# A change to a kernel

A Trainium2 kernel in Tile for eight cores. Each change is traced through the code before it is run; then its result is given, and at the end why.

## The inputs

From the reference program:

~~~python
D_MODEL = 1024
BATCH = 1
SEQ = 1024
DEPTH = 1
DEC_BATCH = 1
DEC_SEQ = 1024
PAST_LEN = 128
D_CONV = D_MODEL
CONV_WIDTH = 3
GLA_HEADS = 4
GLA_DK = D_MODEL // 2
GLA_DV = D_MODEL
HEAD_K = GLA_DK // GLA_HEADS
HEAD_V = GLA_DV // GLA_HEADS
GATE_RANK = 16
GATE_TEMP = 16.0
CHUNK = 64
EPS = 1e-6
SPLIT_SIZES = (D_CONV, D_CONV, D_CONV, D_CONV,
               GLA_DK, GLA_DK, GLA_DV, GLA_DV,
               GATE_RANK, GATE_RANK,
               D_MODEL, D_MODEL)
N_IN = sum(SPLIT_SIZES)
kernel_name = 'hybrid_conv_gla_bidir_encoder'
_drawn_inputs = setup_float32
def setup_float32(seed: int = 0) -> dict:
    key = jax.random.key(0)
    ks = jax.random.split(key, 24)
    f32 = jnp.float32
    nrm = lambda k, shape, s: jax.random.normal(k, shape, f32) * s
    return {
        'x_prompt': nrm(ks[0], (BATCH, SEQ, D_MODEL), 1.0),
        'x_sample': nrm(ks[1], (DEC_BATCH, DEC_SEQ, D_MODEL), 1.0),
        'c_prompt': nrm(ks[2], (BATCH, D_MODEL), 1.0),
        'c_sample': nrm(ks[3], (DEC_BATCH, D_MODEL), 1.0),
        'w_ada': nrm(ks[4], (DEPTH, D_MODEL, 3 * D_MODEL), 0.5 * D_MODEL ** -0.5),
        'b_ada': nrm(ks[5], (DEPTH, 3 * D_MODEL), 0.02),
        'norm_g': 1.0 + nrm(ks[6], (DEPTH, D_MODEL), 0.02),
        'w_in': nrm(ks[7], (DEPTH, D_MODEL, N_IN), D_MODEL ** -0.5),
        'conv_w': nrm(ks[8], (DEPTH, CONV_WIDTH, D_CONV), CONV_WIDTH ** -0.5),
        'conv_b': nrm(ks[9], (DEPTH, D_CONV), 0.02),
        'w_gate_f': nrm(ks[10], (DEPTH, GATE_RANK, GLA_DK), GATE_RANK ** -0.5),
        'b_gate_f': 1.0 + nrm(ks[11], (DEPTH, GLA_DK), 0.5),
        'w_gate_b': nrm(ks[12], (DEPTH, GATE_RANK, GLA_DK), GATE_RANK ** -0.5),
        'b_gate_b': 1.0 + nrm(ks[13], (DEPTH, GLA_DK), 0.5),
        'gla_norm_g': 1.0 + nrm(ks[14], (DEPTH, GLA_DV), 0.02),
        'w_a_out': nrm(ks[15], (DEPTH, D_CONV, D_MODEL), D_CONV ** -0.5),
        'w_b_out': nrm(ks[16], (DEPTH, GLA_DV, D_MODEL), GLA_DV ** -0.5),
        'w_out': nrm(ks[17], (DEPTH, D_MODEL, D_MODEL), D_MODEL ** -0.5),
        'final_norm_g': 1.0 + nrm(ks[18], (D_MODEL,), 0.02),
    }
def setup_float32(seed=0):
    import zlib
    import numpy as np
    out = dict(_drawn_inputs(seed))
    spreads = {}
    factors = {'b_ada': 3.341,
     'norm_g': 7.175,
     'conv_b': 64.0,
     'w_gate_b': 28.408,
     'gla_norm_g': 64.0,
     'final_norm_g': 8.321,
     'w_gate_f': 8.0,
     'b_gate_f': 8.0,
     'b_gate_b': 8.0,
     'w_b_out': 2.79}
    for name, (base, spread) in spreads.items():
        noise = np.random.default_rng([zlib.crc32(name.encode()), seed]).standard_normal(out[name].shape)
        drawn = base * np.exp(spread * noise) if base else spread * noise
        out[name] = __import__('jax').numpy.asarray(drawn.astype(out[name].dtype))
    for name, factor in factors.items():
        out[name] = (out[name] * factor).astype(out[name].dtype)
    return out
def setup_inputs():
    return {k: jnp.asarray(v).astype(jnp.bfloat16) for k, v in setup_float32(0).items()}
~~~

## The kernel

This version passes the check below.

~~~python
import concourse.bass as bass
from concourse import mybir
from concourse.masks import make_identity
F32 = mybir.dt.float32
BF = mybir.dt.bfloat16
I32 = mybir.dt.int32
ACTF = mybir.ActivationFunctionType
OP = mybir.AluOpType
ALL = [list(range(8))]
EPS = 1e-6
def input_shard_spec():
    h4 = ("core_b", "hbm")
    r8 = ("core_a", "core_b", "hbm")
    return {
        "w_ada": (None, None, r8),
        "b_ada": (None, r8),
        "conv_w": (None, None, h4),
        "conv_b": (None, h4),
        "w_gate_f": (None, None, h4),
        "b_gate_f": (None, h4),
        "w_gate_b": (None, None, h4),
        "b_gate_b": (None, h4),
        "gla_norm_g": (None, h4),
    }
def fap(tile_ap, off, dims):
    return bass.AP(tile_ap.tensor, tile_ap.offset + off, [list(tile_ap.ap[0])] + [list(d) for d in dims])
def kernel(tc, ins, outs):
    nc = tc.nc
    pid = nc.partition_id()
    head = pid % 4
    from contextlib import ExitStack
    with ExitStack() as es:
        rg = es.enter_context(tc.tile_pool(name="rg", bufs=1))
        sb = es.enter_context(tc.tile_pool(name="sb", bufs=1))
        wk = es.enter_context(tc.tile_pool(name="wk", bufs=2))
        psum = es.enter_context(tc.tile_pool(name="psum", bufs=1, space=bass.MemoryType.PSUM))
        def pp():
            return psum.tile([128, 512], F32, name="pp", tag="pp", bufs=3)
        def lv(dt=F32, shape=None):
            return psum.tile(shape or [128, 512], dt, name="lv", tag="lv", bufs=3)
        def tp():
            return psum.tile([128, 512], F32, name="tp", tag="tp", bufs=2)
        V, S, G, T = nc.vector, nc.scalar, nc.gpsimd, nc.tensor
        crow = sb.tile([16, 128], BF, name="crow")
        bada = sb.tile([3, 128], BF, name="bada")
        nc.sync.dma_start(out=crow[0:8, :], in_=ins["c_prompt"][0].rearrange("(k p) -> k p", p=128))
        nc.scalar.dma_start(out=crow[8:16, :], in_=ins["c_sample"][0].rearrange("(k p) -> k p", p=128))
        wada = rg.tile([128, 8, 384], BF, name="wada", offset=104 * 1024)
        nc.scalar.dma_start(out=wada[:], in_=ins["w_ada"][0].rearrange("(k p) c -> p k c", p=128))
        nc.sync.dma_start(out=bada[:], in_=ins["b_ada"][0].rearrange("(k p) -> k p", p=128))
        rng = sb.tile([8, 128], BF, name="rng")
        rows = sb.tile([12, 128], BF, name="rows")
        dep = mybir.DependencyInfo(mybir.DependencyClass.Sync, mybir.DependencyReason.DATA)
        xa = rg.tile([128, 8, 1024], BF, name="xa", offset=0)
        xdma = []
        def xload(q, after=None):
            src = [ins[n][0].rearrange("(j p) d -> p j d", p=128)[:, 2 * q:2 * q + 2, :]
                   for n in ("x_prompt", "x_sample")]
            a = nc.sync.dma_start(out=xa[:, 2 * q:2 * q + 2, :], in_=src[0], cond=pid < 4)
            b = nc.sync.dma_start(out=xa[:, 2 * q:2 * q + 2, :], in_=src[1], cond=pid >= 4)
            tc.declare_no_dep(b.ins, a.ins, reason="exactly one of the two runs")
            xdma.append(a)
            for d in (a, b) if after is not None else ():
                tc.add_manual_dep(d.ins, after.ins.name, dep, reason="the modulation goes first")
        win = ins["w_in"][0].rearrange("(k p) c -> p k c", p=128)
        def wload(name, width, parts, eng, off, after=None):
            t = rg.tile([128, 8, width], BF, name=name, offset=off * 1024)
            c = 0
            for base, w in parts:
                d = eng.dma_start(out=t[:, :, c:c + w], in_=win[:, :, bass.ds(head * w + base, w)])
                if after is not None:
                    tc.add_manual_dep(d.ins, after.ins.name, dep, reason="the modulation goes first")
                c += w
            return t
        def wfull(name, off):
            t = rg.tile([128, 8, 1024], BF, name=name, offset=off * 1024)
            v = ins[name][0].rearrange("(k p) c -> p k c", p=128)
            for i in range(2):
                nc.sync.dma_start(out=t[:, 4 * i:4 * i + 4, :], in_=v[:, 4 * i:4 * i + 4, :])
            return t
        xload(0)
        xload(1)
        nc.sync.dma_start(out=rng[:], in_=ins["norm_g"][0].rearrange("(k p) -> k p", p=128))
        wg32 = sb.tile([32, 2, 128], BF, name="wg32")
        wlr = sb.tile([128, 8, 32], BF, name="wlr")
        ms = sb.tile([128, 8], F32, name="ms")
        rs = sb.tile([128, 8], F32, name="rs")
        hT = rg.tile([128, 8, 1024], BF, name="hT", offset=32768)
        eps = sb.tile([128, 1], F32, name="eps")
        vec = sb.tile([128, 23], F32, name="vec")
        def after_x(rd, q):
            tc.add_manual_dep(rd.ins, xdma[q].ins.name, dep, reason="x")
        def stats(q):
            j = 2 * q
            junk = rg.tile([128, 1024], BF, name="junk", offset=(24 + 2 * (q % 2)) * 1024)
            after_x(S.activation(junk[:], xa[:, j, :], ACTF.Square, scale=1.0 / 32, accum_out=ms[:, j:j + 1]), q)
            st = sb.tile([128, 2, 6], F32, name=f"st{q}")
            for h in range(2):
                after_x(V.bn_stats(st[:, h, :], xa[:, j + 1, 512 * h:512 * h + 512]), q)
            ag_ = sb.tile([128, 2], F32, name=f"ag{q}")
            V.bn_aggr(ag_[:], st[:])
            V.scalar_tensor_tensor(ms[:, j + 1:j + 2], ag_[:, 0:1], ag_[:, 0:1], ag_[:, 1:2], OP.mult, OP.add)
        def rsq(q):
            S.activation(rs[:, 2 * q:2 * q + 2], ms[:, 2 * q:2 * q + 2], ACTF.Abs_reciprocal_sqrt, bias=eps[:])
        def normed(j, eng):
            xn = rg.tile([128, 1024], BF, name=f"xn{j}", offset=(88 + 2 * j) * 1024)
            after_x(eng.tensor_scalar(xn[:], xa[:, j, :], rs[:, j:j + 1], None, OP.mult), j // 2)
            return xn
        def transposed(pts, i, xn):
            for k in range(8):
                T.transpose(pts[k // 2][:, k % 2, i * 128:(i + 1) * 128], xn[:, k * 128:(k + 1) * 128], idb[:])
        def evac(pts, hf):
            for k in (0, 2, 1, 3, 6, 7, 4, 5):
                dst = hT[:, k, hf * 512:hf * 512 + 512]
                if k in (2, 3, 7):
                    S.activation(dst, pts[k // 2][:, k % 2, :], ACTF.Identity, bias=shf[:, k:k + 1], scale=gsc[:, k:k + 1])
                else:
                    V.tensor_scalar(dst, pts[k // 2][:, k % 2, :], gsc[:, k:k + 1], shf[:, k:k + 1], OP.mult, OP.add)
        def proj(w, c0, hf):
            p = pp()
            for k in range(8):
                T.matmul(p[:], lhsT=w[:, k, c0:c0 + 128], rhs=hT[:, k, hf * 512:hf * 512 + 512],
                         start=k == 0, stop=k == 7)
            return p
        eg = rg.tile([128, 2, 1024], F32, name="eg", offset=65536)
        kq = rg.tile([128, 2, 1024], BF, name="kq", offset=73728)
        vt = sb.tile([128, 8, 512], BF, name="vt")
        nb = sb.tile([128, 2], F32, name="nb")
        wg = sb.tile([128, 2, 128], BF, name="wg")
        def lr_proj(hf):
            plr = pp()
            for i in range(2):
                for j in range(4):
                    k = j + 4 * i
                    T.matmul(plr[32 * j:32 * j + 32, :], lhsT=wlr[:, k, :], rhs=hT[:, k, hf * 512:hf * 512 + 512],
                             start=i == 0, stop=i == 1, tile_position=(0, 32 * j))
            lr = wk.tile([128, 512], BF, name="lr")
            V.tensor_copy(lr[:], plr[:])
            return lr
        def gates(hf, lr):
            sps = []
            for d in range(2):
                pz = tp()
                T.matmul(pz[:], lhsT=wg[:, d, :], rhs=lr[:], start=True, stop=True)
                sp = rg.tile([128, 512], F32, name="sp", offset=(16 + 2 * d + 4 * hf) * 1024)
                S.activation(sp[:], pz[:], ACTF.Softplus, bias=nb[:, d:d + 1], scale=-1.0)
                sps.append(sp)
            for d in range(2):
                S.activation(eg[:, d, hf * 512:hf * 512 + 512], sps[d][:], ACTF.Exp, scale=-1.0 / 16.0)
        def kproj(hf):
            p = proj(wqk, 0, hf)
            S.copy(kq[:, 0, hf * 512:hf * 512 + 512], p[:])
        def qproj(hf):
            p = proj(wqk, 128, hf)
            S.mul(kq[:, 1, hf * 512:hf * 512 + 512], p[:], 128.0 ** -0.5)
        ET = mybir.EngineType
        with tc.manual_schedule(engines={ET.Pool, ET.Activation, ET.DVE, ET.PE}):
            idb = sb.tile([128, 128], BF, name="idb")
            half_ = sb.tile([128, 8], F32, name="half_")
            G.memset(half_[:], -0.5)
            make_identity(nc, idb[:])
            G.memset(eps[:], EPS)
            s01 = sb.tile([128, 2], F32, name="s01")
            G.iota(s01[:], pattern=[[1, 2]], base=0, channel_multiplier=0, allow_small_or_imprecise_dtypes=True)
            it_s = rg.tile([128, 128], I32, name="it_s", offset=28672)
            it_t = rg.tile([128, 128], I32, name="it_t", offset=29184)
            G.iota(it_s[:], pattern=[[0, 128]], base=0, channel_multiplier=1)
            G.iota(it_t[:], pattern=[[1, 128]], base=0, channel_multiplier=0)
            sel = sb.tile([128, 1], F32, name="sel")
            G.tensor_copy(sel[:], s01[:, bass.ds(pid // 4, 1)])
            rep_ = sb.tile([32, 4, 32], BF, name="rep_")
            G.tensor_copy(rep_[:], idb[0:32, 0:32].unsqueeze(1).to_broadcast([32, 4, 32]))
            G.memset(wg32[:], 0.0)
            ones = sb.tile([128, 128], BF, name="ones")
            G.memset(ones[:], 1.0)
            scratch = tp()
            def warm_up(n):
                for _ in range(n):
                    T.matmul(scratch[:], lhsT=idb[:], rhs=idb[:].unsqueeze(1).to_broadcast([128, 4, 128]), start=True, stop=True)
            warm = sb.tile([128, 2], F32, name="warm")
            S.activation(warm[:, 0:1], half_[:, 0:1], ACTF.Exp)
            pc = lv(BF, [128, 1024])
            T.transpose(pc[:, 0:16], crow[:], idb[0:16, 0:16])
            cex = sb.tile([128, 16], F32, name="cex")
            S.activation(cex[:], pc[:, 0:16], ACTF.Exp, scale=-1.0)
            S.activation(warm[:, 1:2], eps[:], ACTF.Abs_reciprocal_sqrt)
            V.tensor_scalar(cex[:], cex[:], 1.0, None, OP.add)
            V.reciprocal(cex[:], cex[:])
            scT = sb.tile([128, 16], BF, name="scT")
            V.tensor_tensor(scT[:], cex[:], pc[:, 0:16], OP.mult)
            warm_up(6)
            sxt = rg.tile([128, 128], I32, name="sxt", offset=29696)
            V.tensor_tensor(sxt[:], it_s[:], it_t[:], OP.bitwise_xor)
            msk = sb.tile([128, 7, 128], mybir.dt.int8, name="msk")
            for i in range(7):
                V.tensor_scalar(msk[:, i, :], sxt[:], float(1 << i), None, OP.is_ge)
            pb_ = lv(BF, [128, 1024])
            T.transpose(pb_[:, 0:3], bada[:], idb[0:3, 0:3])
            V.tensor_copy(vec[:, 20:23], pb_[:, 0:3])
            pm = lv(shape=[128, 3, 2])
            for b in range(3):
                for k in range(8):
                    T.matmul(pm[:, b, :], lhsT=wada[:, k, b * 128:(b + 1) * 128], rhs=scT[:, k::8], start=k == 0, stop=k == 7)
            modm = sb.tile([128, 3, 2], F32, name="modm")
            mm = V.tensor_tensor(modm[:], pm[:], vec[:, 20:23].unsqueeze(2).to_broadcast([128, 3, 2]), OP.add)
            mall = sb.tile([128, 8, 6], F32, name="mall")
            with tc.collective(replica_groups=ALL, shared_outs=[mall[:]], sems=1, stream="mod") as cc:
                inc = cc.remote_dma_broadcast_einops(mall[:], modm[:].rearrange("p b s -> p (b s)"),
                                                     remote_sem=cc.sems[0], repeat="R p c -> S p R c")
                cc.wait_inc(cc.sems[0], inc, acquire=[mall[:]])
            nc.sync.dma_start(out=wlr[:], in_=win[:, :, 7168:7200])
            def behind(d):
                tc.add_manual_dep(d.ins, mm.ins.name, dep, reason="the modulation goes first")
            wqk = wload("wqk", 256, [(4608, 128), (4096, 128)], nc.sync, 76, after=mm)
            xload(2, after=mm)
            xload(3, after=mm)
            behind(nc.sync.dma_start(out=wg32[0:16, 0, :], in_=ins["w_gate_f"][0]))
            behind(nc.sync.dma_start(out=wg32[16:32, 1, :], in_=ins["w_gate_b"][0]))
            behind(nc.sync.dma_start(out=rows[10:11, :], in_=ins["b_gate_f"][:, :]))
            behind(nc.sync.dma_start(out=rows[11:12, :], in_=ins["b_gate_b"][:, :]))
            wvz = wload("wvz", 512, [(5120, 256), (6144, 256)], nc.sync, 80, after=mm)
            behind(nc.sync.dma_start(out=rows[0:2, :], in_=ins["gla_norm_g"][0].rearrange("(k p) -> k p", p=128)))
            behind(nc.sync.dma_start(out=rows[2:8, :], in_=ins["conv_w"][0].rearrange("w (k p) -> (w k) p", p=128)))
            behind(nc.sync.dma_start(out=rows[8:10, :], in_=ins["conv_b"][0].rearrange("(k p) -> k p", p=128)))
            wacx = wload("wacx", 512, [(1024, 256), (2048, 256)], nc.sync, 48, after=mm)
            pts = [psum.tile([128, 2, 512], BF, name="pt", tag="pp", bufs=3) for _ in range(3)]
            pts.append(psum.tile([128, 2, 512], BF, name="pt", tag="tp", bufs=2))
            warm_up(11)
            stats(0)
            rsq(0)
            stats(1)
            rsq(1)
            xn0, xn1 = normed(0, V), normed(1, V)
            transposed(pts, 0, xn0)
            png = lv(BF, [128, 1024])
            T.transpose(png[:, 0:8], rng[:], idb[0:8, 0:8])
            warm_up(1)
            transposed(pts, 1, xn1)
            transposed(pts, 3, normed(3, V))
            transposed(pts, 2, normed(2, V))
            V.tensor_copy(vec[:, 0:8], png[:, 0:8])
            mods = mall[:].rearrange("p r (b s) -> p (r b) s", s=2)
            own = sb.tile([128, 16], F32, name="own")
            V.tensor_tensor(own[:], mods[:, 0:16, 1], mods[:, 0:16, 0], OP.subtract)
            V.scalar_tensor_tensor(own[:], own[:], sel[:], mods[:, 0:16, 0], OP.mult, OP.add)
            shf = own[:, 0:8]
            gsc = sb.tile([128, 8], F32, name="gsc")
            V.scalar_tensor_tensor(gsc[:], own[:, 8:16], 1.0, vec[:, 0:8], OP.add, OP.mult)
            evac(pts, 0)
            stats(2)
            lr0 = lr_proj(0)
            stats(3)
            rsq(2)
            rsq(3)
            xns = [normed(j, V) for j in range(4, 8)]
            kproj(0)
            qproj(0)
        pts = [psum.tile([128, 2, 512], BF, name="pt", tag="lv", bufs=3) for _ in range(3)]
        pts.append(psum.tile([128, 2, 512], BF, name="pt", tag="tp", bufs=2))
        for i in range(4):
            transposed(pts, i, xns[i])
        evac(pts, 1)
        pv = lv(BF, [128, 1024])
        T.transpose(pv[:, 0:12], rows[:], idb[0:12, 0:12])
        V.tensor_copy(vec[:, 8:20], pv[:, 0:12])
        V.tensor_scalar(nb[:], vec[:, 18:20], -1.0, None, OP.mult)
        pg = lv()
        T.matmul(pg[:, 0:256], lhsT=rep_[:].rearrange("p j q -> p (j q)"), rhs=wg32[:].rearrange("p d c -> p (d c)"),
                 start=True, stop=True)
        V.tensor_copy(wg[:], pg[:, 0:256].rearrange("p (d c) -> p d c", d=2))
        waz = wload("waz", 256, [(3072, 256)], nc.sync, 104)
        wab = wload("wab", 256, [(0, 256)], nc.sync, 108)
        wm = wload("wm", 512, [(7200, 256), (8224, 256)], nc.sync, 56)
        wao = wfull("w_a_out", 88)
        wo = wfull("w_out", 0)
        xres = sb.tile([128, 2, 1024], BF, name="xres")
        nc.sync.dma_start(out=xres[:, 0, :], in_=ins["x_prompt"][0, bass.ds(pid * 128, 128), :])
        nc.sync.dma_start(out=xres[:, 1, :], in_=ins["x_sample"][0, bass.ds(pid * 128, 128), :])
        fg = sb.tile([128, 1024], BF, name="fg")
        behind(nc.sync.dma_start(out=fg[:], in_=ins["final_norm_g"][:].partition_broadcast(128)))
        def vz(c):
            p = pp()
            for k in range(8):
                T.matmul(p[:], lhsT=hT[:, k, c * 128:(c + 1) * 128], rhs=wvz[:, k, :], start=k == 0, stop=k == 7)
            S.copy(vt[:, c, :], p[:])
        gates(0, lr0)
        for hf in range(2):
            if hf == 1:
                gates(1, lr_proj(1))
                kproj(1)
                qproj(1)
            for c in range(4 * hf, 4 * hf + 4):
                vz(c)
        for g in range(2):
            S.activation(vt[:, 4 * g:4 * g + 4, 256:512], vt[:, 4 * g:4 * g + 4, 256:512], ACTF.Silu)
        A = sb.tile([128, 8, 128], BF, name="A")
        X = [rg.tile([128, 4, 512], BF, name="X0", offset=124 * 1024), sb.tile([128, 4, 512], BF, name="X1")]
        tcur = [None, None]
        def gla_init(g):
            sl = slice(g * 512, g * 512 + 512)
            x = X[g]
            G.tensor_copy(x[:, 0, :], kq[:, 0, sl])
            G.tensor_copy(x[:, 3, :], kq[:, 0, sl])
            V.tensor_tensor(x[:, 1, :], kq[:, 1, sl], eg[:, 1, sl], OP.mult)
            V.tensor_tensor(x[:, 2, :], kq[:, 1, sl], eg[:, 0, sl], OP.mult)
            pl = lv(shape=[128, 4, 128])
            for c in range(4):
                cs = slice(g * 512 + c * 128, g * 512 + c * 128 + 128)
                T.matmul(pl[:, c, :], lhsT=kq[:, 0, cs], rhs=kq[:, 1, cs], start=True, stop=True)
            S.copy(A[:, 4 * g:4 * g + 4, :], pl[:])
            tcur[g] = eg[:, :, sl]
        def gla_level(g, li):
            x = X[g]
            m = 1 << li
            n = 512 // (2 * m)
            pl = lv(shape=[128, 4, 128])
            for c in range(4):
                cl_ = slice(c * 128, c * 128 + 128)
                po_ = pl[:, c, :].rearrange("p (n h m) -> p n h m", h=2, m=m)
                for ki, qi, hh in ((0, 2, 1), (3, 1, 0)):
                    qv = x[:, qi, cl_].rearrange("p (n h m) -> p n h m", h=2, m=m)
                    T.matmul(po_[:, :, hh, :], lhsT=x[:, ki, cl_], rhs=qv[:, :, hh, :], start=True, stop=True)
            xv = x[:].rearrange("p a (n h m) -> p a n h m", h=2, m=m)
            tv = tcur[g].rearrange("p a (n h) -> p a n h", h=2)
            for pair, hh in ((0, 0), (2, 1)):
                (G if pair else V).tensor_tensor(xv[:, pair:pair + 2, :, hh, :], xv[:, pair:pair + 2, :, hh, :],
                                tv[:, :, :, 1 - hh].unsqueeze(3).to_broadcast([128, 2, n, m]), OP.mult)
            V.copy_predicated(A[:, 4 * g:4 * g + 4, :], msk[:, li, :].unsqueeze(1).to_broadcast([128, 4, 128]), pl[:])
            cv = tcur[g].rearrange("p a (n h) -> p a n h", h=2)
            tn = sb.tile([128, 2, n], F32, name=f"T{g}_{li}")
            V.tensor_tensor(tn[:], cv[:, :, :, 0], cv[:, :, :, 1], OP.mult)
            tcur[g] = tn[:]
        for g in range(2):
            gla_init(g)
        for li in range(7):
            for g in range(2):
                gla_level(g, li)
        TT = tcur
        def Tc(d, c):
            return TT[c // 4][:, d, c % 4:c % 4 + 1]
        wbo = wfull("w_b_out", 64)
        kh = rg.tile([128, 2, 8, 128], BF, name="kh", offset=112 * 1024)
        for d in range(2):
            idx = 0 if d == 0 else 3
            for g in range(2):
                pk = lv(BF, [128, 1024])
                for c in range(4):
                    T.transpose(pk[:, c * 128:(c + 1) * 128], X[g][:, idx, c * 128:(c + 1) * 128], idb[:])
                S.copy(kh[:, d, 4 * g:4 * g + 4, :], pk[:, 0:512].rearrange("p (c d) -> p c d", c=4))
        St = [None, None]
        Sb = [rg.tile([128, 8, 256], BF, name=f"Sb{d}", offset=(116 + 4 * d) * 1024) for d in range(2)]
        for i in range(7):
            for d in range(2):
                src = i if d == 0 else 7 - i
                dst = src + 1 if d == 0 else src - 1
                pu = lv()
                T.matmul(pu[:, 0:256], lhsT=kh[:, d, src, :], rhs=vt[:, src, 0:256], start=True, stop=True)
                sn = wk.tile([128, 256], F32, name=f"sn{d}")
                if i == 0:
                    V.tensor_copy(sn[:], pu[:, 0:256])
                else:
                    V.scalar_tensor_tensor(sn[:], St[d][:], Tc(d, src), pu[:, 0:256], OP.mult, OP.add)
                S.copy(Sb[d][:, dst, :], sn[:])
                St[d] = sn
        ogT = sb.tile([128, 8, 2, 128], BF, name="ogT")
        oss = sb.tile([128, 8], F32, name="oss")
        ors = sb.tile([128, 8], F32, name="ors")
        for c in range(8):
            g, cl = c // 4, c % 4
            po = tp()
            T.matmul(po[:, 0:256], lhsT=A[:, c, :], rhs=vt[:, c, 0:256], start=True, stop=False)
            if c > 0:
                T.matmul(po[:, 0:256], lhsT=X[g][:, 2, cl * 128:(cl + 1) * 128], rhs=Sb[0][:, c, :], start=False, stop=c == 7)
            if c < 7:
                T.matmul(po[:, 0:256], lhsT=X[g][:, 1, cl * 128:(cl + 1) * 128], rhs=Sb[1][:, c, :], start=False, stop=True)
            junk = wk.tile([128, 256], BF, name="junk", tag="junk")
            S.activation(junk[:], po[:, 0:256], ACTF.Square, accum_out=oss[:, c:c + 1])
            G.tensor_scalar(oss[:, c:c + 1], oss[:, c:c + 1], 1.0 / 256, EPS, OP.mult, OP.add)
            G.tensor_tensor(ors[:, c:c + 1], oss[:, c:c + 1], half_[:, 0:1], OP.pow)
            og = wk.tile([128, 256], BF, name="og", bufs=2)
            V.scalar_tensor_tensor(og[:], po[:, 0:256], ors[:, c:c + 1], vt[:, c, 256:512], OP.mult, OP.mult)
            pt = lv(BF, [128, 1024])
            for b in range(2):
                T.transpose(pt[:, b * 128:(b + 1) * 128], og[:, b * 128:(b + 1) * 128], idb[:])
            for b in range(2):
                S.mul(ogT[:, c, b, :], pt[:, b * 128:(b + 1) * 128], vec[:, 8 + b:9 + b])
        agT = sb.tile([128, 8, 2, 128], BF, name="agT")
        for b in range(2):
            pd = sb.tile([128, 1028], BF, name=f"pd{b}")
            G.memset(pd[:, 0:2], 0.0)
            G.memset(pd[:, 1026:1028], 0.0)
            for hf in range(2):
                p = proj(wacx, b * 128, hf)
                ac = wk.tile([128, 512], BF, name="ac", bufs=2)
                S.copy(ac[:], p[:])
                p = proj(wacx, 256 + b * 128, hf)
                V.tensor_tensor(pd[:, 2 + hf * 512:2 + hf * 512 + 512], p[:], ac[:], OP.mult)
            u = wk.tile([128, 1024], BF, name="u", bufs=2)
            V.tensor_scalar(u[:], pd[:, 2:1026], vec[:, 12 + b:13 + b], vec[:, 16 + b:17 + b], OP.mult, OP.add)
            V.scalar_tensor_tensor(u[:], pd[:, 1:1025], vec[:, 10 + b:11 + b], u[:], OP.mult, OP.add)
            V.scalar_tensor_tensor(u[:], pd[:, 3:1027], vec[:, 14 + b:15 + b], u[:], OP.mult, OP.add)
            for hf in range(2):
                sl = slice(hf * 512, hf * 512 + 512)
                p = proj(waz, b * 128, hf)
                sz = wk.tile([128, 512], BF, name="sz", bufs=2)
                S.activation(sz[:], p[:], ACTF.Silu)
                p = proj(wab, b * 128, hf)
                V.tensor_tensor(sz[:], p[:], sz[:], OP.mult)
                V.tensor_tensor(agT[:, 4 * hf:4 * hf + 4, b, :], sz[:].rearrange("p (c t) -> p c t", t=128),
                                u[:, sl].rearrange("p (c t) -> p c t", t=128), OP.mult)
        def a2a(dst, src, stream):
            with tc.collective(replica_groups=ALL, shared_outs=[dst[:]], sems=1, stream=stream) as cc:
                inc = cc.remote_dma_broadcast_einops(
                    dst[:].rearrange("p r b t -> p r (b t)"), src[:].rearrange("p r b t -> p r (b t)"),
                    remote_sem=cc.sems[0], rearrange="R p S f -> S p R f")
                cc.wait_inc(cc.sems[0], inc, acquire=[dst[:]])
        agA = rg.tile([128, 8, 2, 128], BF, name="agA", offset=16384)
        a2a(agA, agT, "ag")
        wos = [rg.tile([128, 8, 1024], BF, name="wos", offset=112 * 1024), wo]
        for s in range(2):
            gb = wk.tile([128, 1024], BF, name="gb")
            for hf in range(2):
                p = lv()
                for k in range(4):
                    dg = wk.tile([128, 128], BF, name="dg", bufs=4)
                    V.tensor_scalar(dg[:], idb[:], mods[:, 16 + 4 * hf + k, s:s + 1], None, OP.mult)
                    T.matmul(p[:, k * 128:(k + 1) * 128], lhsT=ones[:], rhs=dg[:], start=True, stop=True)
                S.mul(gb[:, hf * 512:hf * 512 + 512], p[:], 0.5)
            for k in range(8):
                V.tensor_tensor(wos[s][:, k, :], wo[:, k, :], gb[:], OP.mult)
        mAs = []
        for br in range(2):
            mT = sb.tile([128, 8, 2, 128], BF, name=f"mT{br}")
            for b in range(2):
                for hf in range(2):
                    p = proj(wm, br * 256 + b * 128, hf)
                    S.activation(mT[:, 4 * hf:4 * hf + 4, b, :], p[:].rearrange("p (c t) -> p c t", t=128), ACTF.Tanh,
                                 scale=0.5)
            mA = rg.tile([128, 8, 2, 128], BF, name=f"mA{br}", offset=(24 + 4 * br) * 1024)
            if br == 1:
                ogA = rg.tile([128, 8, 2, 128], BF, name="ogA", offset=20480)
                a2a(ogA, ogT, "og")
            a2a(mA, mT, f"m{br}")
            mAs.append(mA)
        from concourse.libnrt import PhysicalAddress, get_dma_mask_from_physical, logical_to_physical_core_id
        mg = rg.tile([128, 8, 2, 128], BF, name="mg", offset=81920)
        for cb in range(8):
            p = pp()
            pv_ = p[:, 0:256].rearrange("p (s t) -> p s t", s=2)
            for k in range(8):
                h, b = k // 2, k % 2
                T.matmul(pv_, lhsT=wao[:, k, cb * 128:(cb + 1) * 128], rhs=agA[:, h::4, b, :], start=k == 0, stop=k == 7)
            V.scalar_tensor_tensor(mg[:, cb], mAs[0][:, cb // 2::4, cb % 2, :], 1.0, pv_, OP.add, OP.mult)
        fss = sb.tile([128, 4], F32, name="fss")
        frs = sb.tile([128, 2], F32, name="frs")
        for s in range(2):
            for cb in range(8):
                p = pp()
                for k in range(8):
                    h, b = k // 2, k % 2
                    T.matmul(p[:, 0:128], lhsT=wbo[:, k, cb * 128:(cb + 1) * 128], rhs=ogA[:, 4 * s + h, b, :],
                             start=k == 0, stop=k == 7)
                t2 = wk.tile([128, 128], BF, name="t2")
                V.scalar_tensor_tensor(t2[:], mAs[1][:, 4 * s + cb // 2, cb % 2, :], 1.0, p[:, 0:128], OP.add, OP.mult)
                V.tensor_tensor(mg[:, cb, s, :], mg[:, cb, s, :], t2[:], OP.add)
            ys = []
            for hf in range(2):
                sl = slice(hf * 512, hf * 512 + 512)
                p = tp()
                for cb in range(8):
                    T.matmul(p[:], lhsT=mg[:, cb, s, :], rhs=wos[s][:, cb, sl], start=cb == 0, stop=False)
                T.matmul(p[:], lhsT=idb[:], rhs=xres[:, s, sl], start=False, stop=True)
                junk = wk.tile([128, 512], BF, name="junk2")
                S.activation(junk[:], p[:], ACTF.Square, scale=1.0 / 32, accum_out=fss[:, 2 * s + hf:2 * s + hf + 1])
                ys.append(p)
            V.tensor_scalar(fss[:, 2 * s:2 * s + 1], fss[:, 2 * s:2 * s + 1], fss[:, 2 * s + 1:2 * s + 2], None, OP.add)
            S.activation(frs[:, s:s + 1], fss[:, 2 * s:2 * s + 1], ACTF.Abs_reciprocal_sqrt, bias=eps[:])
            dst = outs[s][0].rearrange("(r p) c -> p r c", p=128)
            for hf in range(2):
                sl = slice(hf * 512, hf * 512 + 512)
                fin = rg.tile([128, 512], BF, name=f"fin{s}{hf}", offset=84 * 1024 + (2 * s + hf) * 1024)
                V.scalar_tensor_tensor(fin[:], ys[hf][:], frs[:, s:s + 1], fg[:, sl], OP.mult, OP.mult)
                gall = rg.tile([128, 8, 512], BF, name=f"gall{s}{hf}", offset=(32 + 16 * s + 8 * hf) * 1024)
                with tc.collective(replica_groups=ALL, shared_outs=[gall[:]], sems=1, stream=f"fin{s}{hf}") as cc:
                    for arm in tc.SwitchCoreId([mybir.EngineType.Pool], n=512):
                        rank = arm.logical % 8
                        first = arm.logical - rank
                        def phys(r):
                            return logical_to_physical_core_id(first + r, arm.node_id_4, trn_type="TRN2")
                        if rank == 0:
                            cc.wait_entry_barrier(synchronizes=[gall[:]])
                            total = sum(get_dma_mask_from_physical(phys(r), phys(0)).bit_count() for r in range(1, 8))
                            cc.wait_inc(cc.sems[0], total, acquire=[gall[:]])
                        else:
                            to = PhysicalAddress.from_phys(phys(0), node_id=arm.node_id_4)
                            cc.remote_dma(gall[:, rank, :], fin[:], remote_sem=cc.sems[0], pid=to.pnc,
                                          routing_id=to.rid, dma_engine_mask=get_dma_mask_from_physical(phys(rank), phys(0)))
                nc.sync.dma_start(out=dst[:, 0, sl], in_=fin[:], cond=pid == 0)
                nc.sync.dma_start(out=dst[:, 1:8, sl], in_=gall[:, 1:8, :], cond=pid == 0)
~~~

## The check

Each version is built for the chip and then run in the instruction-level simulator with its race detector on. The run must end, and the outputs must be finite and agree with the reference within bounds. A version can fail by a data race, a semaphore race, a deadlock, NaN or inf, wrong values, a read of memory that it has not written, or a refusal by the build. The simulator fills memory that was never written with NaN and refuses most reads of bytes that still belong to an earlier tile. Tile gives a tile its slot at its first write; tiles of one tag take their slots in the order in which the code first writes them, while other ready work may be reordered; a deadlock over slots is found when the kernel is built.

## Change 1, to the kernel above

~~~diff
--- before.py
+++ after.py
@@ -47,7 +47,7 @@
         nc.scalar.dma_start(out=crow[8:16, :], in_=ins["c_sample"][0].rearrange("(k p) -> k p", p=128))
         wada = rg.tile([128, 8, 384], BF, name="wada", offset=104 * 1024)
         nc.scalar.dma_start(out=wada[:], in_=ins["w_ada"][0].rearrange("(k p) c -> p k c", p=128))
-        nc.sync.dma_start(out=bada[:], in_=ins["b_ada"][0].rearrange("(k p) -> k p", p=128))
+        nc.gpsimd.dma_start(out=bada[:], in_=ins["b_ada"][0].rearrange("(k p) -> k p", p=128))
         rng = sb.tile([8, 128], BF, name="rng")
         rows = sb.tile([12, 128], BF, name="rows")
         dep = mybir.DependencyInfo(mybir.DependencyClass.Sync, mybir.DependencyReason.DATA)
@@ -128,25 +128,33 @@
         nb = sb.tile([128, 2], F32, name="nb")
         wg = sb.tile([128, 2, 128], BF, name="wg")
         def lr_proj(hf):
-            plr = pp()
-            for i in range(2):
-                for j in range(4):
-                    k = j + 4 * i
-                    T.matmul(plr[32 * j:32 * j + 32, :], lhsT=wlr[:, k, :], rhs=hT[:, k, hf * 512:hf * 512 + 512],
-                             start=i == 0, stop=i == 1, tile_position=(0, 32 * j))
-            lr = wk.tile([128, 512], BF, name="lr")
-            V.tensor_copy(lr[:], plr[:])
+            p = pp()
+            for c in range(4):
+                for k in range(8):
+                    T.matmul(p[:, c * 32:c * 32 + 32], lhsT=hT[:, k, hf * 512 + c * 128:hf * 512 + c * 128 + 128],
+                             rhs=wlr[:, k, :], start=k == 0, stop=k == 7)
+            lt = wk.tile([128, 128], BF, name="lt")
+            V.tensor_copy(lt[:], p[:, 0:128])
+            return lt
+        def lr_turn(lt):
+            p = lv(BF, [128, 1024])
+            T.transpose(p[:, 0:128], lt[:], idb[:])
+            lr = wk.tile([128, 128], BF, name="lr")
+            V.tensor_copy(lr[:], p[:, 0:128])
             return lr
         def gates(hf, lr):
             sps = []
             for d in range(2):
                 pz = tp()
-                T.matmul(pz[:], lhsT=wg[:, d, :], rhs=lr[:], start=True, stop=True)
+                for c in range(4):
+                    T.matmul(pz[:, c * 128:c * 128 + 128], lhsT=wg[32 * c:32 * c + 32, d, :], rhs=lr[32 * c:32 * c + 32, :],
+                             start=True, stop=True, tile_position=(32 * c, 0))
                 sp = rg.tile([128, 512], F32, name="sp", offset=(16 + 2 * d + 4 * hf) * 1024)
                 S.activation(sp[:], pz[:], ACTF.Softplus, bias=nb[:, d:d + 1], scale=-1.0)
                 sps.append(sp)
             for d in range(2):
-                S.activation(eg[:, d, hf * 512:hf * 512 + 512], sps[d][:], ACTF.Exp, scale=-1.0 / 16.0)
+                last = S.activation(eg[:, d, hf * 512:hf * 512 + 512], sps[d][:], ACTF.Exp, scale=-1.0 / 16.0)
+            return last
         def kproj(hf):
             p = proj(wqk, 0, hf)
             S.copy(kq[:, 0, hf * 512:hf * 512 + 512], p[:])
@@ -177,6 +185,7 @@
             def warm_up(n):
                 for _ in range(n):
                     T.matmul(scratch[:], lhsT=idb[:], rhs=idb[:].unsqueeze(1).to_broadcast([128, 4, 128]), start=True, stop=True)
+            warm_up(3)
             warm = sb.tile([128, 2], F32, name="warm")
             S.activation(warm[:, 0:1], half_[:, 0:1], ACTF.Exp)
             pc = lv(BF, [128, 1024])
@@ -225,7 +234,7 @@
             wacx = wload("wacx", 512, [(1024, 256), (2048, 256)], nc.sync, 48, after=mm)
             pts = [psum.tile([128, 2, 512], BF, name="pt", tag="pp", bufs=3) for _ in range(3)]
             pts.append(psum.tile([128, 2, 512], BF, name="pt", tag="tp", bufs=2))
-            warm_up(11)
+            warm_up(16)
             stats(0)
             rsq(0)
             stats(1)
@@ -254,6 +263,7 @@
             rsq(3)
             xns = [normed(j, V) for j in range(4, 8)]
             kproj(0)
+            lr0 = lr_turn(lr0)
             qproj(0)
         pts = [psum.tile([128, 2, 512], BF, name="pt", tag="lv", bufs=3) for _ in range(3)]
         pts.append(psum.tile([128, 2, 512], BF, name="pt", tag="tp", bufs=2))
@@ -286,13 +296,14 @@
         gates(0, lr0)
         for hf in range(2):
             if hf == 1:
-                gates(1, lr_proj(1))
+                gated = gates(1, lr_turn(lr_proj(1)))
                 kproj(1)
                 qproj(1)
             for c in range(4 * hf, 4 * hf + 4):
                 vz(c)
         for g in range(2):
-            S.activation(vt[:, 4 * g:4 * g + 4, 256:512], vt[:, 4 * g:4 * g + 4, 256:512], ACTF.Silu)
+            sl_ = S.activation(vt[:, 4 * g:4 * g + 4, 256:512], vt[:, 4 * g:4 * g + 4, 256:512], ACTF.Silu)
+            tc.add_manual_dep(sl_.ins, gated.ins.name, dep, reason="one table switch")
         A = sb.tile([128, 8, 128], BF, name="A")
         X = [rg.tile([128, 4, 512], BF, name="X0", offset=124 * 1024), sb.tile([128, 4, 512], BF, name="X1")]
         tcur = [None, None]
@@ -443,32 +454,32 @@
             a2a(mA, mT, f"m{br}")
             mAs.append(mA)
         from concourse.libnrt import PhysicalAddress, get_dma_mask_from_physical, logical_to_physical_core_id
-        mg = rg.tile([128, 8, 2, 128], BF, name="mg", offset=81920)
-        for cb in range(8):
-            p = pp()
-            pv_ = p[:, 0:256].rearrange("p (s t) -> p s t", s=2)
-            for k in range(8):
-                h, b = k // 2, k % 2
-                T.matmul(pv_, lhsT=wao[:, k, cb * 128:(cb + 1) * 128], rhs=agA[:, h::4, b, :], start=k == 0, stop=k == 7)
-            V.scalar_tensor_tensor(mg[:, cb], mAs[0][:, cb // 2::4, cb % 2, :], 1.0, pv_, OP.add, OP.mult)
         fss = sb.tile([128, 4], F32, name="fss")
         frs = sb.tile([128, 2], F32, name="frs")
+        def phys(arm, r):
+            return logical_to_physical_core_id(arm.logical - arm.logical % 8 + r, arm.node_id_4, trn_type="TRN2")
         for s in range(2):
+            mg = rg.tile([128, 8, 128], BF, name=f"mg{s}", offset=(80 + 2 * s) * 1024)
             for cb in range(8):
                 p = pp()
                 for k in range(8):
-                    h, b = k // 2, k % 2
-                    T.matmul(p[:, 0:128], lhsT=wbo[:, k, cb * 128:(cb + 1) * 128], rhs=ogA[:, 4 * s + h, b, :],
+                    T.matmul(p[:, 0:128], lhsT=wao[:, k, cb * 128:(cb + 1) * 128], rhs=agA[:, 4 * s + k // 2, k % 2, :],
+                             start=k == 0, stop=k == 7)
+                V.scalar_tensor_tensor(mg[:, cb, :], mAs[0][:, 4 * s + cb // 2, cb % 2, :], 1.0, p[:, 0:128], OP.add, OP.mult)
+            for cb in range(8):
+                p = pp()
+                for k in range(8):
+                    T.matmul(p[:, 0:128], lhsT=wbo[:, k, cb * 128:(cb + 1) * 128], rhs=ogA[:, 4 * s + k // 2, k % 2, :],
                              start=k == 0, stop=k == 7)
                 t2 = wk.tile([128, 128], BF, name="t2")
                 V.scalar_tensor_tensor(t2[:], mAs[1][:, 4 * s + cb // 2, cb % 2, :], 1.0, p[:, 0:128], OP.add, OP.mult)
-                V.tensor_tensor(mg[:, cb, s, :], mg[:, cb, s, :], t2[:], OP.add)
+                V.tensor_tensor(mg[:, cb, :], mg[:, cb, :], t2[:], OP.add)
             ys = []
             for hf in range(2):
                 sl = slice(hf * 512, hf * 512 + 512)
                 p = tp()
                 for cb in range(8):
-                    T.matmul(p[:], lhsT=mg[:, cb, s, :], rhs=wos[s][:, cb, sl], start=cb == 0, stop=False)
+                    T.matmul(p[:], lhsT=mg[:, cb, :], rhs=wos[s][:, cb, sl], start=cb == 0, stop=False)
                 T.matmul(p[:], lhsT=idb[:], rhs=xres[:, s, sl], start=False, stop=True)
                 junk = wk.tile([128, 512], BF, name="junk2")
                 S.activation(junk[:], p[:], ACTF.Square, scale=1.0 / 32, accum_out=fss[:, 2 * s + hf:2 * s + hf + 1])
@@ -476,24 +487,27 @@
             V.tensor_scalar(fss[:, 2 * s:2 * s + 1], fss[:, 2 * s:2 * s + 1], fss[:, 2 * s + 1:2 * s + 2], None, OP.add)
             S.activation(frs[:, s:s + 1], fss[:, 2 * s:2 * s + 1], ACTF.Abs_reciprocal_sqrt, bias=eps[:])
             dst = outs[s][0].rearrange("(r p) c -> p r c", p=128)
-            for hf in range(2):
-                sl = slice(hf * 512, hf * 512 + 512)
-                fin = rg.tile([128, 512], BF, name=f"fin{s}{hf}", offset=84 * 1024 + (2 * s + hf) * 1024)
-                V.scalar_tensor_tensor(fin[:], ys[hf][:], frs[:, s:s + 1], fg[:, sl], OP.mult, OP.mult)
-                gall = rg.tile([128, 8, 512], BF, name=f"gall{s}{hf}", offset=(32 + 16 * s + 8 * hf) * 1024)
-                with tc.collective(replica_groups=ALL, shared_outs=[gall[:]], sems=1, stream=f"fin{s}{hf}") as cc:
+            fin = rg.tile([128, 1024], BF, name=f"fin{s}", offset=(84 + 2 * s) * 1024)
+            n = 4 if s else 2
+            w = 1024 // n
+            stores = []
+            for i in range(n):
+                sl = slice(i * w, i * w + w)
+                yl = slice(i * w % 512, i * w % 512 + w)
+                V.scalar_tensor_tensor(fin[:, sl], ys[i * w // 512][:, yl], frs[:, s:s + 1], fg[:, sl], OP.mult, OP.mult)
+                gall = rg.tile([128, 8, w], BF, name=f"gall{s}{i}", offset=32 * 1024 + 16 * 1024 * s + 16 * w * i)
+                with tc.collective(replica_groups=ALL, shared_outs=[gall[:]], sems=1, stream=f"fin{s}{i}") as cc:
                     for arm in tc.SwitchCoreId([mybir.EngineType.Pool], n=512):
                         rank = arm.logical % 8
-                        first = arm.logical - rank
-                        def phys(r):
-                            return logical_to_physical_core_id(first + r, arm.node_id_4, trn_type="TRN2")
+                        mask = [get_dma_mask_from_physical(phys(arm, r), phys(arm, 0)) for r in range(8)]
                         if rank == 0:
                             cc.wait_entry_barrier(synchronizes=[gall[:]])
-                            total = sum(get_dma_mask_from_physical(phys(r), phys(0)).bit_count() for r in range(1, 8))
-                            cc.wait_inc(cc.sems[0], total, acquire=[gall[:]])
+                            cc.wait_inc(cc.sems[0], sum(m.bit_count() for m in mask[1:]), acquire=[gall[:]])
                         else:
-                            to = PhysicalAddress.from_phys(phys(0), node_id=arm.node_id_4)
-                            cc.remote_dma(gall[:, rank, :], fin[:], remote_sem=cc.sems[0], pid=to.pnc,
-                                          routing_id=to.rid, dma_engine_mask=get_dma_mask_from_physical(phys(rank), phys(0)))
-                nc.sync.dma_start(out=dst[:, 0, sl], in_=fin[:], cond=pid == 0)
+                            to = PhysicalAddress.from_phys(phys(arm, 0), node_id=arm.node_id_4)
+                            cc.remote_dma(gall[:, rank, :], fin[:, sl], remote_sem=cc.sems[0], pid=to.pnc,
+                                          routing_id=to.rid, dma_engine_mask=mask[rank])
+                stores.append((sl, gall))
+            nc.sync.dma_start(out=dst[:, 0, :], in_=fin[:], cond=pid == 0)
+            for sl, gall in stores:
                 nc.sync.dma_start(out=dst[:, 1:8, sl], in_=gall[:, 1:8, :], cond=pid == 0)
~~~

### Trace

1. The diff, hunk by hunk.
 - `bada` moves from the sync queue to the gpsimd queue.
 - `lr_proj` puts tokens on partitions: one `pp` bank, columns 0:128, copied to a new `wk` tile `lt`. New `lr_turn` takes an `lv` bank and writes `lr`, now [128,128].
 - `gates` issues four K=32 matmuls per `pz` (tag `tp`), with `tile_position=(32 * c, 0)`, and returns its last activation.
 - `warm_up(3)` is added, and 11 becomes 16. Both write `scratch`.
 - `lr_turn(lr0)` is placed between `kproj(0)` and `qproj(0)`; the `hf == 1` call is nested.
 - The two Silu activations gain a manual dependency on `gated`.
 - `mg` becomes one tile per sample; `fin` one tile per sample; `gall` two pieces for s=0 and four for s=1. `phys` takes `arm`, a `mask` list is built, and the stores move to the end.

2. `bada`: [3,128] bf16 with no cast, and the gpsimd queue may carry it. Its reader is `T.transpose(pb_[:, 0:3], bada[:], ...)`, which Tile orders behind the load. Closed.

3. `lr_proj` shapes. For c=0, k=0: lhsT `hT[:, 0, hf*512:hf*512+128]` is [128,128], rhs `wlr[:, 0, :]` is [128,32], out is `p[:, 0:32]`. For c=3: columns 96:128. Does `start` of group c=1 spoil group c=0 in the same bank? The first matmul clears the written bits and not the data, as the Trainium skill's PSUM page states, and group 0 has already had its k=7 matmul. Nothing accumulates into it again, so all 128 columns hold complete sums. These matmuls use all 128 rows, hence one row tile.

4. `lr_turn`. `lt[t, 32c+q]` is feature q of token 128c+t. The transpose gives `p[32c+q, t]`, bf16 into a bf16 bank, an even unit-step run of 128. `lr[32c+q, t]` follows. `rep_` puts four copies of the 32-row identity side by side, so `wg[32c+q, d, :]` equals `wg32[q, d, :]`. Contracting rows 32c..32c+31 therefore gives the gate for chunk c. The values agree with the old sum of four partials, apart from bf16 rounding.

5. Slots of `lv`. Order in the manual block: `pc`, `pb_`, `pm`, `png`, then the `lr_turn` bank. `png` takes a bank after `pc` is consumed by `scT`; the new one follows `pb_`, whose reader is the copy to `vec[:, 20:23]`, far earlier. Could the manual order cycle? PE reaches the transpose after `kproj(0)`; it waits for the `lt` copy, which stands on DVE before `stats(3)`. DVE reaches the `lr` copy after the `normed` calls, none of which waits on PE work after this transpose. The three `pts` then recycle `pm`, `png` and this bank, all read earlier. For hf=1 the bank comes after `pg` and before the first `pl`, matching first-write order. No cycle.

6. `pp` slots: the three `pts`, then lr, k, q. Same count and order as before. `lt` and `lr` have two buffers and two uses each.

7. `gates`, by hand for d=0:
 - c=0: rows 0:32 of `wg` and `lr`, out `pz[:, 0:128]`, position (0,0).
 - c=1: rows 32:64, out `pz[:, 128:256]`, position (32,0).
 - c=3: rows 96:128, out `pz[:, 384:512]`, position (96,0).
 Row starts match the positions, and the output starts at partition 0, so each operand is placed legally.
 `pz` is `psum.tile([128, 512], F32)`, exactly one 2 KiB bank. Four different row tiles thus write one bank, all four quadrants, 128 fp32 columns each. Does anything keep them apart?

8. Nothing printed does. The four calls are consecutive on PE, with no wait or other reader between. The Trainium skill's TensorE page says that matmuls at distinct row groups run concurrently, with starts about 4 ns apart. Completion in program order does not separate their writes in time. The PSUM page states that different row tiles cannot access one bank at the same time and that software must order them; it reports the collision error at four or more fp32 columns per matmul. Disjoint columns do not help, since the conflict goes by bank and quadrant. Tile gives two TensorE instructions queue order only, and its safety carves out precisely different row tiles into one bank. The removed code used column tiles `(0, 32 * j)`, writing disjoint partitions, which may share a bank. So the new form is an unordered bank conflict, in all four `pz` tiles.

9. Warm-ups: `scratch` is written only by PE, and `idb` precedes on Pool. The count does not alter results.

10. Silu dependency: `add_manual_dep(sl_.ins, gated.ins.name, ...)` uses the same direction as `behind`. `gated` is an earlier activation with no need of Silu output, and `vt` readers come later. No cycle.

11. Final `mg`: `agA[:, 4 * s + k // 2, k % 2, :]` is the s-th element of the old `h::4` slice. `mAs[0]` likewise gives `4 * s + cb // 2`. Bytes: `mg0` 80–82 KiB, `mg1` 82–84, `fin0` 84–86, `fin1` 86–88, all inside the old ranges.

12. Pieces. s=0: w=512, `gall` 8 KiB at 32 and 40 KiB. s=1: w=256, 4 KiB at 48, 52, 56 and 60. For s=1, i=3: `sl` 768:1024, `ys[1]`, `yl` 256:512. Correct, and the last ends at 64 KiB. The regions overlay `hT`, `wacx` and `wm` as before, with the entry barrier naming `gall`.

13. Collective counts: rank 0 waits for the sum over `mask[1:]`, ranks 1 to 7, each sender raising by its own mask. Each piece has its own collective and semaphore. `fin[:, sl]` is written before its send, and later pieces write other columns. The store of `dst[:, 0, :]` follows all pieces. `mask` also evaluates rank 0 to itself; that helper's body is not printed, and the value is unused.

14. Ranking. The row-tile conflict of steps 7 and 8 is present on every schedule, first met at `gates(0, lr0)`. The self-mask call is only unknown. The rest closes. The remaining doubt is whether the detector follows concurrency inside PE; if it treats PE as one ordered stream, values are right and the version would go through. The forecast is a data race through the PSUM bank of `pz`.

Verdict before the run: it fails with a data race (chance of passing: 40 in 100).

### Result

The version failed with a data race.

~~~text
concourse.bass_interp.WorkerRaceCondition: Worker process crashed during simulation: 1 (exit code 1), 2 (exit code 1), 3 (exit code 1), 4 (exit code 1), 5 (exit code 1), 6 (exit code 1), 7 (exit code 1), 8 (exit code 1)
Worker 1 raised bass_rust.PsumBankConflict: PSUM bank conflict (core 0): PE WRITE(tp_501) and the earlier PE WRITE(tp_501) both use PSUM bank 1, partitions 0-31, and nothing orders them: the earlier instruction is PE instruction #364 and engine PE is only synchronized with PE instructions through #348. PSUM collision: two Tensor Engine matmuls from different row tiles (stationary operands at SBUF partitions 0 and 32, tiling mode 32x128) write the same PSUM bank quadrant (partitions 0-127 and 0-127) without ordering. The PE array runs different row tiles of one tiling mode concurrently; on trn2 [cut]
Prior Instruction I-502 :  PE Matmult out=[dt.float32@tp_501_set:[[512, 128], [1, 128]]] in=[dt.bfloat16@lr_419_set:[[128, 32], [1, 128]], dt.bfloat16@wg_139_set:[[256, 32], [1, 128]]] start_tensor_calc=True stop_tensor_calc=True tile_size=(32, 128) tile_position=(0, 0) ldweights=False  layer=timed_kernel
Current Instruction I-503 :  PE Matmult out=[dt.float32@tp_501_set+128:[[512, 128], [1, 128]]] in=[dt.bfloat16@lr_419_set+4096:[[128, 32], [1, 128]], dt.bfloat16@wg_139_set+8192:[[256, 32], [1, 128]]] start_tensor_calc=True stop_tensor_calc=True tile_size=(32, 128) tile_position=(32, 0) ldweights=False  layer=timed_kernel
Prior Instruction Traceback:
File "kernel.py", line 296, in kernel
gates(0, lr0)
File "kernel.py", line 150, in gates
T.matmul(pz[:, c * 128:c * 128 + 128], lhsT=wg[32 * c:32 * c + 32, d, :], rhs=lr[32 * c:32 * c + 32, :],
~~~

## Trying a fix

Steps 7 and 8 found this fault: I-502 and I-503 are the c=0 and c=1 matmuls of `gates(0, lr0)`, at positions (0, 0) and (32, 0), both into `tp_501`, bank 1. One row tile per bank is needed; turning the features onto partitions 0-31 supplies it.

~~~diff
--- before.py
+++ after.py
@@ -139,7 +139,8 @@
         def lr_turn(lt):
             p = lv(BF, [128, 1024])
-            T.transpose(p[:, 0:128], lt[:], idb[:])
-            lr = wk.tile([128, 128], BF, name="lr")
-            V.tensor_copy(lr[:], p[:, 0:128])
+            for c in range(4):
+                T.transpose(p[0:32, c * 128:c * 128 + 128], lt[:, c * 32:c * 32 + 32], idb[:])
+            lr = wk.tile([32, 512], BF, name="lr")
+            V.tensor_copy(lr[:], p[0:32, 0:512])
             return lr
         def gates(hf, lr):
@@ -147,7 +148,5 @@
             for d in range(2):
                 pz = tp()
-                for c in range(4):
-                    T.matmul(pz[:, c * 128:c * 128 + 128], lhsT=wg[32 * c:32 * c + 32, d, :], rhs=lr[32 * c:32 * c + 32, :],
-                             start=True, stop=True, tile_position=(32 * c, 0))
+                T.matmul(pz[:], lhsT=wg[0:32, d, :], rhs=lr[:], start=True, stop=True)
                 sp = rg.tile([128, 512], F32, name="sp", offset=(16 + 2 * d + 4 * hf) * 1024)
                 S.activation(sp[:], pz[:], ACTF.Softplus, bias=nb[:, d:d + 1], scale=-1.0)
~~~

Each `pz` now has one writer, and the four transposes read all 128 rows, so no bank meets two row tiles. `wg[0:32]` equals `wg32`, and `lr[q, 128c+t]` is feature q of token 128c+t, so values hold. `lr` grows by 768 bytes in each of two buffers, which a count of the printed tiles allows. The risks are the 32-partition transpose output and a later fault in the final collectives, which the first one hid. Chance of passing: 83 in 100.

The patched version passed the check.

The pass confirms that one full-width matmul into each `pz` cures the conflict; the patched version was not run on a chip. "One row tile per bank is needed" is too strong: the message objects to writes "without ordering". The patch gives up the four 32-row matmuls, and rows 32 to 127 of `wg` are now unread. `gates` could instead contract 128 rows of a zero-padded, block-diagonal `lr`.

## Why change 1 failed

The deciding rule stands in the Trainium skill's PSUM page: different row tiles must not write one bank at the same time, and software has to order them. Before the change, one matmul over all 128 rows filled each `pz`.

The fault is real on trn2 and not only in the simulator: the PSUM page reports error 1004 for such writes at four or more fp32 columns per matmul, and here each has 128. This kernel on a chip: not run.

The trace in hindsight. Steps 7 and 8 decided the case and hold. Step 8's four affected `pz` tiles recount as two halves times two directions; the message names the first conflict.

The result settles the doubt in step 14: the detector does follow concurrency inside PE. Step 13 left open the unused self-mask, whose helper body is not printed. The patched version keeps that line and passes, so it stops neither the build nor the simulator. The column-tile contrast in step 8 also holds: the removed `lr_proj` wrote separate 32-partition groups.

To carry over. When a matmul is split by contraction rows with distinct row positions in `tile_position`, check whether two of the pieces write the same PSUM bank and quadrant; separate columns and PE issue order do not make that safe.
